# A change to a kernel

A Trainium2 kernel in raw Bass. Each change is traced through the code before it is run; then its result is given, and at the end why.

## The inputs

From the reference program:

~~~python
D_MODEL = 1024
BATCH = 1
SEQ = 1024
DEPTH = 1
HEAD_DIM = 64
BLOCK_Q = 128
NORM_EPS = 1e-6
NEG_INF = -1e30
ATTN_SCALE = HEAD_DIM ** -0.5
SWA_HEADS = 4
SWA_KV_HEADS = 2
SWA_GROUP = SWA_HEADS // SWA_KV_HEADS
SWA_WINDOW = 128
FOX_HEADS = 4
SB_HEADS = 4
DSA_HEADS = 4
IDX_HEADS = 4
IDX_DIM = 64
IDX_SCALE = IDX_DIM ** -0.5
DSA_TOPK_MAX = 256
T5_BUCKETS = 32
T5_MAX_DISTANCE = 128
T5_HEADS = SWA_HEADS + DSA_HEADS
N_BRANCHES = 4
BRANCH_WIDTH = 4 * HEAD_DIM
N_GROUPS = 4
EXPERTS_PER_GROUP = 8
N_EXPERTS = N_GROUPS * EXPERTS_PER_GROUP
EXPERT_FF = 512
TOP_K_IN_GROUP = 2
MOE_BLOCK = 128
IN_COLS = sum(IN_SPLITS)
kernel_name = 'hybrid_gated_swa_fox_stickbreak_dsa_hmoe'
_drawn_inputs = setup_inputs
def setup_inputs(seed: int = 0) -> dict:
    key = jax.random.key(seed)
    ks = jax.random.split(key, 17)
    f32 = jnp.float32
    nrm = lambda k, shp: jax.random.normal(k, shp, f32)
    return {
        'x': nrm(ks[0], (BATCH, SEQ, D_MODEL)),
        'norm_mix_g': 1.0 + 0.02 * nrm(ks[1], (DEPTH, D_MODEL)),
        'w_in': nrm(ks[2], (DEPTH, D_MODEL, IN_COLS)) * D_MODEL ** -0.5,
        'forget_bias': jax.random.uniform(ks[3], (DEPTH, FOX_HEADS), f32, 1.0, 5.0),
        'attn_sinks': 0.5 * nrm(ks[4], (DEPTH, SWA_HEADS)),
        'qk_gain': 1.0 + 0.02 * nrm(ks[5], (DEPTH, 3, 2, HEAD_DIM)),
        'w_branch': nrm(ks[6], (DEPTH, N_BRANCHES, BRANCH_WIDTH, D_MODEL)) * BRANCH_WIDTH ** -0.5,
        'w_out': nrm(ks[7], (DEPTH, D_MODEL, D_MODEL)) * D_MODEL ** -0.5,
        't5_table': 0.5 * nrm(ks[8], (T5_BUCKETS, T5_HEADS)),
        'norm_ffn_g': 1.0 + 0.02 * nrm(ks[9], (DEPTH, D_MODEL)),
        'w_router_group': nrm(ks[10], (DEPTH, D_MODEL, N_GROUPS)) * D_MODEL ** -0.5,
        'b_router_group': 0.01 * nrm(ks[11], (DEPTH, N_GROUPS)),
        'w_router_expert': nrm(ks[12], (DEPTH, D_MODEL, N_EXPERTS)) * D_MODEL ** -0.5,
        'b_router_expert': 0.01 * nrm(ks[13], (DEPTH, N_EXPERTS)),
        'w_expert_up': nrm(ks[14], (DEPTH, N_EXPERTS, D_MODEL, 2 * EXPERT_FF)) * D_MODEL ** -0.5,
        'w_expert_down': nrm(ks[15], (DEPTH, N_EXPERTS, EXPERT_FF, D_MODEL)) * EXPERT_FF ** -0.5,
    }
def setup_inputs(seed=0):
    import zlib
    import numpy as np
    out = dict(_drawn_inputs(seed))
    spreads = {}
    factors = {'attn_sinks': 200.0, 'qk_gain': 4.021, 'b_router_group': 10.437, 'b_router_expert': 3.004}
    for name, (base, spread) in spreads.items():
        noise = np.random.default_rng([zlib.crc32(name.encode()), seed]).standard_normal(out[name].shape)
        drawn = base * np.exp(spread * noise) if base else spread * noise
        out[name] = jnp.asarray(drawn.astype(out[name].dtype))
    for name, factor in factors.items():
        out[name] = (out[name] * factor).astype(out[name].dtype)
    return out
~~~

## The kernel

This version passes the check below. Parts that the changes do not touch are left out, as marked.

~~~python
from contextlib import ExitStack, contextmanager
import numpy as np
import concourse.bass as bass
from concourse import mybir
ALU = mybir.AluOpType
ACT = mybir.ActivationFunctionType
AX = mybir.AxisListType.X
F32 = mybir.dt.float32
FR = mybir.dt.float32r
BF16 = mybir.dt.bfloat16
I32 = mybir.dt.int32
U32 = mybir.dt.uint32
P = 128
D = 1024
T = 1024
KC = D // P
NT = T // P
HALF = 512
HD = 64
NH = 4
# ... lines 21 to 25 left out
QK_CHUNKS = 17
# ... lines 27 to 29 left out
V_ROW = V_HEADS * (HD + 1)
TOPK = 256
BAND = 2 * P
# ... lines 33 to 36 left out
GROUPS, PER_GROUP, EXPERTS, FF = 4, 8, 32, 512
MAX_BLOCKS = 48
SLOTS = (MAX_BLOCKS + 4) * P
PAIR, RING, RAW = 2, 4, 12
UP_PAIRS, DOWN_PAIRS = KC // PAIR, FF // P // PAIR
PAIRS = UP_PAIRS + DOWN_PAIRS
FOUND = 4
@contextmanager
def semaphores(nc):
    made = []
    def sem(name):
        made.append(nc.alloc_semaphore(name))
        return made[-1]
    yield sem
    nc.clear_and_free_semaphores(made)
    nc.all_engine_barrier()
def next_address(nc):
    return (nc.sbuf_base + 31) // 32 * 32
def multiply(pe, out, lhs, rhs, after_first=None):
    for k, ((a_hi, a_lo), (b_hi, b_lo)) in enumerate(zip(lhs, rhs)):
        pe.matmul(out, a_hi, b_hi, start=(k == 0), stop=False)
        pe.matmul(out, a_hi, b_lo, start=False, stop=False)
        last = pe.matmul(out, a_lo, b_hi, start=False, stop=(k == len(lhs) - 1))
        if k == 0 and after_first is not None:
            after_first()
    return last
# ... lines 63 to 66 left out
def build(nc, a, out):
    def dram(name, shape, dt=F32):
        return nc.dram_tensor(name, shape, dt, kind="Internal").ap()
    qkh = dram("qkh", (QK_CHUNKS * P, T))
    qkl = dram("qkl", (QK_CHUNKS * P, T))
    vtok = dram("vtok", (T, V_ROW))
    gatesT = dram("gatesT", (4 * KC, P, T))
    crow = dram("crow", (2, NH, 4, T))
    t5line = dram("t5line", (2, NH, T5_LINE))
    h2d = dram("h2d", (T, D))
    slots = dram("slots", (SLOTS, 2), I32)
    with ExitStack() as top:
# ... lines 79 to 84 stand in the diff
            sel_at = {i: sum(range(3, i + 1)) for i in range(2, NT)}
            late = mem.enter_context(ExitStack())
            with ExitStack() as early:
                hT = [early.enter_context(nc.sbuf_tensor(f"hT{n}", [P, KC, T], FR)) for n in ("_hi", "_lo")]
                stream = GateStream(nc, early, early.enter_context(semaphores(nc)))
                project(nc, a, ident, hT, stream, selm, sel_at, qkh, qkl, vtok)
                slots_qk = HeadSlots(nc, late, late.enter_context(semaphores(nc)))
# ... lines 92 to 101 stand in the diff
        sb = lambda n, s, d=F32: c.enter_context(nc.sbuf_tensor(n, s, d))
        self.raw = [sb(f"gs_raw{s}", [P, KC * P]) for s in range(3)]
# ... lines 104 to 109 stand in the diff
        self.w_low = sem("gs_w_low")
V_PIECES = 6
GATE_PIECE = V_PIECES + QK_CHUNKS
UNITS = [(i, h) for i in (7, 2, 6, 3, 5, 4) for h in range(NH)]
PICK_PAIRS = ((7, 2), (6, 3), (5, 4))
FIRST_UNIT_CHUNK = 5
EARLY_ROUNDS = (QK_CHUNKS - FIRST_UNIT_CHUNK - 2) + (QK_CHUNKS - FIRST_UNIT_CHUNK - 6)
def project(nc, a, ident, hT, stream, selm, sel_at, qkh, qkl, vtok):
# ... lines 118 to 121 left out
    with ExitStack() as c:
        sb = lambda n, s, d=F32: c.enter_context(nc.sbuf_tensor(n, s, d))
        sem = c.enter_context(semaphores(nc))
        raw, wh, wl = stream.raw, stream.wh, stream.wl
        w_loaded, w_high, w_low = stream.w_loaded, stream.w_high, stream.w_low
# ... lines 127 to 138 left out
        oh, ol = stream.out_parts
# ... lines 140 to 145 left out
        r = xt[0:2]
# ... lines 147 to 153 stand in the diff
        g_loaded = sem("pj_g_loaded")
# ... lines 155 to 174 left out
        rectified = sem("pj_rectified")
# ... lines 176 to 196 left out
        def _(sp):
# ... lines 198 to 201 left out
            def load(p):
                if p >= 3:
                    sp.wait_ge(w_low, p - 2)
                if p < 4:
                    src, n = a["w_v0"][p], 2 * HALF
                elif p < V_PIECES:
                    src, n = a["w_v1"][p - 4], 4 * V1
                elif p < GATE_PIECE:
                    src, n = a["w_qk"][p - V_PIECES], KC * P
                else:
                    src, n = a["w_gate"][p - GATE_PIECE], KC * P
                sp.dma_start(raw[p % 3][:, 0:n], src).then_inc(w_loaded[p % 3], 16)
            def store_v(n):
# ... lines 215 to 217 left out
                sp.dma_start(vtok[t * P:(t + 1) * P, f:f + w], v_stage[n % 2][:, 0:w]).then_inc(v_stored[n % 2], 16)
            def store(k):
                sp.wait_ge(o_low, k + 1)
# ... lines 221 to 229 stand in the diff
            load_x(3)
# ... lines 231 to 276 left out
            def low(p):
                pool.wait_ge(w_high, p + 1)
                hi, lo, src = parts_of(p)
                pool.tensor_tensor(lo, src, hi.bitcast(F32), ALU.subtract).then_inc(w_low, 1)
# ... lines 281 to 462 left out
        def _(pe):
            pe.wait_ge(consts, 6)
            def turn_x(t):
                pe.wait_ge(x_scaled, t + 1)
                if t >= 2:
                    pe.wait_ge(h_low, t - 1)
                for k in range(KC):
                    last = pe.transpose(pt[t % 2][:, k, :], xt[t % 3][:, k * P:(k + 1) * P], ident[:, :])
                last.then_inc(x_turned, 1)
# ... lines 472 to 513 left out
            def v_tile(n, halves, w, between={}):
# ... lines 515 to 519 left out
                for q in range(KC):
# ... lines 521 to 525 left out
                    if q == KC - 1:
# ... lines 527 to 535 stand in the diff
            for n in range(NT, 2 * NT):
# ... lines 537 to 541 left out
            for k in range(2, QK_CHUNKS):
                first = (k - FIRST_UNIT_CHUNK) * 4
# ... lines 544 to 547 left out
                if normed(k - 1):
# ... lines 549 to 554 stand in the diff
        sem = c.enter_context(semaphores(nc))
# ... lines 556 to 569 left out
        go = [sb(f"sg_go{s}", [P, T]) for s in range(2)]
# ... lines 571 to 577 stand in the diff
        lines_made = sem("sg_lines_made")
# ... lines 579 to 591 left out
        gated = sem("sg_gated")
# ... lines 593 to 596 left out
        place = lambda k: (GATE_PIECE + k) % 3
        side = lambda k: (GATE_PIECE + k) % 2
# ... lines 599 to 601 left out
            def load(k):
                sp.wait_ge(w_low, GATE_PIECE + k - 2)
                sp.dma_start(raw[place(k)][:, :], a["w_gate"][k]).then_inc(w_loaded[place(k)], 16)
# ... lines 605 to 639 left out
            def low(k):
                pool.wait_ge(w_high, GATE_PIECE + k + 1)
                w2 = wh[side(k)][:, :, :].rearrange("p k n -> p (k n)")
                pool.tensor_tensor(wl[side(k)][:, :, :].rearrange("p k n -> p (k n)"), raw[place(k)][:, :],
                                   w2.bitcast(F32), ALU.subtract).then_inc(w_low, 1)
# ... lines 645 to 682 left out
        def _(act):
# ... lines 684 to 689 left out
            def high(k):
                act.wait_ge(w_loaded[place(k)], raw_count(k))
                act.wait_ge(gated, k * 2 - 2)
                act.activation(wh[side(k)][:, :, :], raw[place(k)][:, :].rearrange("p (k n) -> p k n", k=KC),
                               ACT.Copy).then_inc(w_high, 1)
            def sigmoid(k):
                for h in range(2):
# ... lines 697 to 703 stand in the diff
                if k + 2 < NG:
# ... lines 705 to 707 left out
        def _(dve):
# ... lines 709 to 770 left out
            dve.wait_ge(tiles_made, 2 + NH)
# ... lines 772 to 784 stand in the diff
                    pe.wait_ge(table_set, 2)
# ... lines 786 to 796 left out
    def __init__(self, sem):
        self.sem, self.n = sem, 0
# ... lines 799 to 803 left out
KINDS = ("sb", "dsa", "swa", "fox")
# ... lines 805 to 817 left out
    def __init__(self, nc, c, sem):
        sb = lambda n, s, d=F32: c.enter_context(nc.sbuf_tensor(n, s, d, side="right"))
        self.parts = {n: [] for n in ("q", "kh", "kl", "qc")}
        self.shared, self.shared_at = [], []
        self.t5 = sb("at_t5", [P, 2 * NH, BAND])
        self.t5_at = nc.sbuf_top
        self.far = sb("at_far", [P, NH])
        self.sink = sb("at_sink", [P, NH])
        self.sink_neg = sb("at_sink_neg", [P, NH])
        self.identb = sb("at_identb", [P, P], BF16)
        self.causal = sb("at_causal", [P, P], BF16)
        self.strict = sb("at_strict", [P, P], BF16)
        self.loaded = [sem(f"at_qk_loaded{s}") for s in range(SLOTS_QK)]
        self.masks_done = sem("at_masks_done")
        self.zeroed = sem("at_zeroed")
        self.add(nc, c, (0, 1))
# ... lines 834 to 845 left out
def load_head(sp, slots, H, qkh, qkl, crow):
# ... lines 847 to 857 left out
    if kind == "fox":
        sp.dma_start(slots.qc[s][0:HD, :].bitcast(F32), q[0]).then_inc(slots.loaded[s], 16)
        sp.dma_start(slots.kl[s][0:HD, :].bitcast(F32), k[1]).then_inc(slots.loaded[s], 16)
        sp.dma_start(slots.qc[s][HD:HD + 4, :].bitcast(F32), crow[0, h]).then_inc(slots.loaded[s], 16)
        sp.dma_start(slots.kl[s][HD:HD + 4, :].bitcast(F32), crow[1, h]).then_inc(slots.loaded[s], 16)
# ... lines 863 to 869 stand in the diff
# ... lines 870 to 885 left out
    ORDER = [branch[kind] for kind in KINDS]
# ... lines 887 to 890 left out
    with ExitStack() as c:
        sb = lambda n, s, d=F32: c.enter_context(nc.sbuf_tensor(n, s, d))
        sem = c.enter_context(semaphores(nc))
# ... lines 894 to 899 left out
        keep_at, keep = [], []
# ... lines 901 to 928 left out
        ROW = 4 * T
# ... lines 930 to 936 left out
            def __init__(self, name, high_at, low_at):
                self.raw = over(f"{name}_raw", [P, T], low_at)
                self.high = over(f"{name}_high", [P, T], high_at, FR)
                self.low = over(f"{name}_low", [P, T], low_at, FR)
# ... lines 941 to 950 left out
# ... lines 951 to 956 stand in the diff
# ... lines 957 to 967 left out
        made = sem("at_made")
        o_low = sem("mg_o_low")
        g_loaded = [sem(f"mg_g_loaded{s}") for s in range(4)]
# ... lines 971 to 974 left out
        gated = sem("mg_gated")
# ... lines 976 to 982 left out
        scaled = sem("or_scaled")
# ... lines 984 to 1019 left out
        def o_parts(g):
            pair, half, _ = groups[g][2]
            H = 2 * pair
# ... lines 1023 to 1026 left out
        def _(sp):
# ... lines 1028 to 1087 left out
            for tile in range(NT):
# ... lines 1089 to 1091 left out
                    load_x(tile + 2)
# ... lines 1093 to 1104 stand in the diff
                pool.tensor_tensor(lo, raw, hi.bitcast(F32), ALU.subtract).then_inc(o_low, 1)
        @block.scalar
        def _(act):
# ... lines 1108 to 1200 left out
        def _(dve):
# ... lines 1202 to 1295 left out
            for n in range(NP):
# ... lines 1297 to 1306 left out
                dve.tensor_tensor(tmp[m % 2], s_ps[n % 2][:, :], gt[n % 4], ALU.mult).then_inc(gated, 1)
                dve.wait_ge(gated, n + 1)
# ... lines 1309 to 1317 stand in the diff
            wo_lo(4)
# ... lines 1319 to 1361 left out
        def _(pe):
# ... lines 1363 to 1508 left out
            turn_x2(LAST, KC // 2, KC, NT + 1)
# ... lines 1510 to 1528 stand in the diff
    src = view[e] if isinstance(e, int) else view[bass.ds(e, 1)].rearrange("a p k f -> p (a k) f")
    sp.dma_start(ring.raw[slot][:, :, :], src[:, k:k + PAIR, :]).then_inc(ring.w_loaded[slot], 16)
def split_high(act, ring, slot, r):
    act.activation(ring.wh[r][:, :, :], ring.raw[slot][:, :, :], ACT.Copy).then_inc(ring.w_high, 1)
# ... lines 1533 to 1535 left out
def route_and_experts(nc, a, ident, lg, eblk, pairs, slots, h2d, out, ring, landed):
    with ExitStack() as c:
        sb = lambda n, s, d=F32: c.enter_context(nc.sbuf_tensor(n, s, d))
        sem = c.enter_context(semaphores(nc))
# ... lines 1540 to 1544 left out
        goh = sb("rt_goh", [P, NT, GROUPS])
# ... lines 1546 to 1553 left out
        eoh = [sb(f"rt_eoh{k}", E8) for k in range(2)]
# ... lines 1555 to 1557 left out
        full = sb("rt_full", [P, 2, NT, EXPERTS], BF16)
        ones = sb("rt_ones", [P, P], BF16)
        before = sb("rt_before", [P, P], BF16)
        steps = sb("rt_steps", [P, NT])
# ... lines 1562 to 1564 left out
        base = sb("rt_base", [P, EXPERTS])
# ... lines 1566 to 1570 left out
        spot = sb("rt_spot", [P, P], BF16)
# ... lines 1572 to 1577 stand in the diff
        halfc = sb("rt_halfc", [1, MAX_BLOCKS // 2])
        evens = sb("rt_evens", [1, MAX_BLOCKS // 2])
        empty = sb("rt_empty", [P, SLOTS // P, 2], I32)
        FC = FF // P
        wh, wl = ring.wh, ring.wl
        w_loaded, w_high, w_low, used = ring.w_loaded, ring.w_high, ring.w_low, ring.used
        ids_x = [sb(f"ex_ids_x{s}", [P, 2], I32) for s in range(2)]
        ids_o = [sb(f"ex_ids_o{s}", [P, 2], I32) for s in range(2)]
        xg = [sb(f"ex_xg{s}", [P, D]) for s in range(2)]
        xa = [sb(f"ex_xa{s}", [P, D]) for s in range(2)]
        xh = [sb(f"ex_xh{s}", [P, KC, P], FR) for s in range(2)]
        xl = [sb(f"ex_xl{s}", [P, KC, P], FR) for s in range(2)]
        gl = sb("ex_gl", [P, FF])
        act_ = sb("ex_act", [P, FF])
        ah = sb("ex_ah", [P, FC, P], FR)
        al = sb("ex_al", [P, FC, P], FR)
        xp = c.enter_context(nc.psum_tensor("ex_xp", [P, KC, P], F32))
        gp = c.enter_context(nc.psum_tensor("ex_gp", [P, FF], F32))
        upp = c.enter_context(nc.psum_tensor("ex_upp", [P, FF], F32))
        ap_ = c.enter_context(nc.psum_tensor("ex_ap", [P, FC, P], F32))
        yp = c.enter_context(nc.psum_tensor("ex_yp", [P, D], F32))
# ... lines 1599 to 1601 left out
        slot = xa[1][:, 768:1024].rearrange("p (t e) -> p t e", t=NT)
        at_spot = [xa[0][:, k * HALF:(k + 1) * HALF].bitcast(BF16).rearrange("p (t s) -> p t s", t=NT) for k in range(2)]
        cmp = xa[1][:, 512:768].rearrange("p (e t) -> p e t", e=EXPERTS)
        ranks = yp[:, 0:NT * EXPERTS].rearrange("p (t e) -> p t e", t=NT)
# ... lines 1606 to 1608 left out
        zeroed = sem("rt_zeroed")
# ... lines 1610 to 1621 left out
        ids_o_loaded = [sem(f"ex_ids_o_loaded{s}") for s in range(2)]
        gathered = [sem(f"ex_gathered{s}") for s in range(2)]
        scattered = [sem(f"ex_scattered{s}") for s in range(2)]
# ... lines 1625 to 1631 left out
        a_turned = sem("ex_a_turned")
# ... lines 1633 to 1638 stand in the diff
        trips = lambda eng: eng.value_load(pairs[0:1, 0:1], min_val=EXPERTS // 2 - 1, max_val=MAX_BLOCKS // 2 - 1)
# ... lines 1640 to 1660 stand in the diff
                    if j == UP_PAIRS:
                        e = expert(b)
                    sp.wait_ge(w_low, position(b, j) - RAW + 1)
                    load_pair(sp, a, ring, place(s, j), e, j)
# ... lines 1665 to 1672 left out
        def _(dve):
# ... lines 1674 to 1676 left out
            def step(ins):
                done[0] += 1
                ins.then_inc(d, 1)
                dve.wait_ge(d, done[0])
# ... lines 1681 to 1686 left out
            def first_max(oh, scores, top, rank, work, k):
                step(dve.tensor_tensor(work, scores, bc(top, [P, NT, k]), ALU.is_equal))
                step(dve.tensor_tensor(work, work, rank.unsqueeze(1).to_broadcast([P, NT, k]), ALU.mult))
# ... lines 1690 to 1698 stand in the diff
            marks["group"] = done[0]
# ... lines 1700 to 1716 left out
            step(dve.tensor_tensor(cmp, count[:, :].unsqueeze(2).to_broadcast(S),
                                   steps[:, :].unsqueeze(1).to_broadcast(S), ALU.is_gt))
# ... lines 1719 to 1727 stand in the diff
                for k in range(2):
# ... lines 1729 to 1731 left out
            def number_tokens(b):
                dve.wait_ge(ids_summed, b + 1)
                dve.tensor_scalar(found[:, b:b + 1], ids_ps[:, b, 0:1], ids_ps[:, b, 1:2], float(T), ALU.add,
                                  ALU.add).then_inc(ids_ready, 1)
            def find_next(b):
                step(dve.tensor_scalar(shifted[:, :, :], posf[:, :, :], -float(b * P), None, ALU.add))
                dve.wait_ge(ids_ready, b)
                find(b, shifted)
# ... lines 1740 to 1745 stand in the diff
                                   evens[:, :], ALU.is_gt))
# ... lines 1747 to 1764 left out
            def low(b, s, j, skipped=0):
                dve.wait_ge(w_high, position(b, j) + 1 - skipped)
                split_low(dve, ring, place(s, j), place(s, j) % RING)
            def x_lo(b, s):
                dve.wait_ge(x_high, b + 1)
                dve.tensor_tensor(xl[s][:, :, :], xp[:, :, :], xh[s][:, :, :].bitcast(F32), ALU.subtract).then_inc(x_low, 1)
            def gate_up(b, last_up):
# ... lines 1772 to 1780 stand in the diff
            low_in_route(IN_ROUTE[2])
# ... lines 1782 to 1792 stand in the diff
            n = trips(dve)
# ... lines 1794 to 1805 left out
            low(n * 2, 0, 3)
# ... lines 1807 to 1816 stand in the diff
                ins.then_inc(consts, 1)
            F = dict(allow_small_or_imprecise_dtypes=True)
            const(pool.iota(rank4[:, :], pattern=[[-1, GROUPS]], base=GROUPS, channel_multiplier=0, **F))
# ... lines 1820 to 1840 stand in the diff
            pool.sem_inc(ring.w_loaded[0], 16)
            pool.sem_inc(ring.w_loaded[1], 16)
# ... lines 1843 to 1919 left out
        def _(act):
            act.sem_inc(ring.w_high, FIRST)
            act.preload_act_table_set("natural_log_exp_and_others")
            def high_in_route(p):
                act.wait_ge(ring.w_loaded[p], 16)
# ... lines 1925 to 1935 stand in the diff
                act.wait_ge(used, position(b, j) - RING + 1)
                split_high(act, ring, place(s, j), place(s, j) % RING)
            def loads(it, s):
                return it * 16 + 16 + 16 * s
            def x_hi(b, s):
                act.wait_ge(x_turned, b + 1)
                act.activation(xh[s][:, :, :], xp[:, :, :], ACT.Copy).then_inc(x_high, 1)
# ... lines 1943 to 1951 stand in the diff
                act.wait_ge(used, last_down)
                act.activation(xa[s][:, :], yp[:, :], ACT.Copy, scale=ids_o[s][:, 1:2].bitcast(F32)).then_inc(scaled, 1)
# ... lines 1954 to 1974 left out
            high(n * 2, 0, 3, loads(n, 0))
# ... lines 1976 to 1989 stand in the diff
            flat = lambda ap: ap.rearrange("p t e -> p (t e)")
            pe.wait_ge(consts, CONSTS)
# ... lines 1992 to 2003 left out
            def sum_ids(b):
                for k in range(2):
                    pe.wait_ge(d, marks["at_spot", b, k])
                    for t in range(NT):
                        last = pe.matmul(ids_ps[:, b, :], at_spot[k][:, t, :], number[:, t, :],
                                         start=(k == 0 and t == 0), stop=(k == 1 and t == NT - 1))
                last.then_inc(ids_summed, 1)
            sum_ids(0)
            pe.wait_ge(d, marks["ebcol"])
# ... lines 2013 to 2021 stand in the diff
                    pe.wait_ge(x_low, b)
                for k in range(KC):
                    last = pe.transpose(xp[:, k, :], xg[s][:, k * P:(k + 1) * P], ident[:, :])
                last.then_inc(x_turned, 1)
# ... lines 2026 to 2038 left out
            def up(b, s, first, r0, between=None):
# ... lines 2040 to 2042 left out
                for j in range(UP_PAIRS):
                    pe.wait_ge(w_low, first + j + 1)
# ... lines 2045 to 2062 stand in the diff
            pe.wait_ge(planned, 1)
            n = trips(pe)
            with pe.Fori(0, n) as it:
                for s in range(2):
                    b = it * 2 + s
                    up(b + 1, 1 - s, position(b, 0), place(s, 0), lambda j: turn_x(b + 2, s, it * 16 + 32) if j == 1 else None)
# ... lines 2069 to 2077 stand in the diff
    w = np.asarray(inputs["w_in"])[0]
    rows = lambda m: np.ascontiguousarray(m.reshape(-1, P, m.shape[-1]).transpose(1, 0, 2))
    zeros = lambda n: np.zeros((D, n), w.dtype)
    cols = [w[:, i_k:i_k + 64], w[:, f_g:f_g + 4], zeros(28), w[:, i_w:i_w + 4], zeros(28), w[:, i_q:i_q + 256],
# ... lines 2082 to 2132 left out
~~~

## The check

Each version is built for the chip and then run in the instruction-level simulator with its race detector on. The run must end, and the outputs must be finite and agree with the reference within bounds. A version can fail by a data race, a semaphore race, a deadlock, NaN or inf, wrong values, a read of memory that it has not written, or a refusal by the build. The simulator fills memory that was never written with NaN and refuses most reads of bytes that still belong to an earlier tile. The race detector takes semaphore waits and drains, with what follows from them, as order. Queue order serves between TensorE's matmuls and transposes, except in the row-tile case below; on another engine it does not order a compute instruction's write after an earlier compute instruction's read, whatever the distance. It also counts as data races, when nothing orders them, two engines on one PSUM bank and 32-partition quadrant, reads included; two matmuls from different row tiles of one tiling mode into one bank and quadrant; and two Pool instructions in which different Q7 cores both read or both write the same 16 partitions, the cores being counted from each operand's start partition. A wait on an engine's compute instruction covers its earlier compute instructions. Most reads of SBUF or PSUM bytes last written under another tensor's name are refused, padding included.

## Change 1, to the kernel above

~~~diff
--- before.py
+++ after.py
@@ -79,6 +79,7 @@
         ident = top.enter_context(nc.sbuf_tensor("ident", [P, P], F32))
         lg = top.enter_context(nc.sbuf_tensor("lg", [P, NT, 36], F32))
         sem = top.enter_context(semaphores(nc))
+        ring = WeightRing(nc, sem, next_address(nc))
         landed = [[sem(f"{name}_stored{s}") for s in range(2)] for name in ("x2", "h2")]
         with ExitStack() as mem:
             selm = mem.enter_context(nc.sbuf_tensor("selm", [P, sum(range(3, NT + 1)), P], F32))
@@ -92,10 +93,10 @@
                 select_and_gate(nc, a, hT, stream, slots_qk, selm, sel_at, qkh, qkl, gatesT, crow, t5line)
             oh_at = next_address(nc)
             oh, ol = [mem.enter_context(nc.sbuf_tensor(f"o{n}", [P, KC, T], FR)) for n in ("_hi", "_lo")]
-            mix(nc, a, ident, lg, slots_qk, selm, sel_at, oh_at, oh, ol, qkh, qkl, vtok, crow, gatesT, out, h2d, landed)
+            mix(nc, a, ident, lg, slots_qk, selm, sel_at, oh_at, oh, ol, qkh, qkl, vtok, crow, gatesT, out, h2d, landed, ring)
+        ring.add_parts(nc, top)
         eblk = top.enter_context(nc.sbuf_tensor("eblk", [1, MAX_BLOCKS + 2], I32))
         pairs = top.enter_context(nc.sbuf_tensor("pairs", [1, 1], I32))
-        ring = weight_ring(nc, top)
         route_and_experts(nc, a, ident, lg, eblk, pairs, slots, h2d, out, ring, landed)
 class GateStream:
     def __init__(self, nc, c, sem):
@@ -104,6 +105,7 @@
         self.wh = [sb(f"gs_wh{s}", [P, KC, P], FR) for s in range(2)]
         self.wl = [sb(f"gs_wl{s}", [P, KC, P], FR) for s in range(2)]
         self.out_parts = [sb(f"gs_out{part}", [P, T], FR) for part in ("_hi", "_lo")]
+        self.banks = [c.enter_context(nc.psum_tensor(f"gs_banks{s}", [P, KC, P], F32)) for s in range(2)]
         self.w_loaded = [sem(f"gs_w_loaded{s}") for s in range(3)]
         self.stored = sem("gs_stored")
         self.w_high = sem("gs_w_high")
@@ -147,7 +149,7 @@
         vh1 = iq[:, 0:2, :].rearrange("p a t -> p (a t)")[:, 0:KC * V1].rearrange("p (k n) -> p k n", k=KC)
         vl1 = iq[:, 2:4, :].rearrange("p a t -> p (a t)")[:, 0:KC * V1].rearrange("p (k n) -> p k n", k=KC)
         ps = [[c.enter_context(nc.psum_tensor(f"pj_ps{s}{h}", [P, HALF], F32)) for h in range(2)] for s in range(2)]
-        pt = [c.enter_context(nc.psum_tensor(f"pj_pt{s}", [P, KC, P], F32)) for s in range(2)]
+        pt = stream.banks
         si = pt[0][:, :, :].rearrange("p k n -> p (k n)")
         nps = [pt[1][:, 4 * h:4 * h + 4, :].rearrange("p k n -> p (k n)") for h in range(2)]
         x_loaded = [sem(f"pj_x_loaded{s}") for s in range(3)]
@@ -221,9 +223,9 @@
                 for o, t in zip(outs, (oh, ol)):
                     sp.dma_start(o[k], t[:, :].bitcast(F32)).then_inc(stored, 16)
             load_x(0)
+            sp.dma_start(g[:, :], a["norm_mix_g"].to_broadcast([P, D])).then_inc(g_loaded, 16)
+            load(0)
             load_x(1)
-            load(0)
-            sp.dma_start(g[:, :], a["norm_mix_g"].to_broadcast([P, D])).then_inc(g_loaded, 16)
             load_x(2)
             load(1)
             load(2)
@@ -527,9 +529,9 @@
                         last.then_inc(v_multiplied, 1)
                     if q in between:
                         turn_x(between[q])
-            for t in range(3):
-                turn_x(t)
-            turns = [{1: 3, 5: 4}, {1: 5, 5: 6}, {1: 7}]
+            turn_x(0)
+            turn_x(1)
+            turns = [{1: 2, 5: 3}, {1: 4, 5: 5}, {1: 6, 5: 7}]
             for n in range(NT):
                 v_tile(n, (vh, vl), HALF, turns[n] if n < len(turns) else {})
             pe.wait_ge(w_low, V_PIECES)
@@ -549,6 +551,13 @@
                     hooks[0][2] = lambda k=k: means(k - 1)
                 for h in range(2):
                     half(k, h, hooks[h])
+            pe.wait_ge(w_low, GATE_PIECE + 1)
+            pe.wait_ge(rectified, len(UNITS))
+            side = GATE_PIECE % 2
+            for h in range(2):
+                cols = slice(h * HALF, (h + 1) * HALF)
+                multiply(pe, si[:, cols], [(wh[side][:, q, :], wl[side][:, q, :]) for q in range(KC)],
+                         [(hT[0][:, q, cols], hT[1][:, q, cols]) for q in range(KC)])
 def select_and_gate(nc, a, hT, stream, slots, selm, sel_at, qkh, qkl, gatesT, crow, t5line):
     with ExitStack() as c:
         sb = lambda n, s, d=F32: c.enter_context(nc.sbuf_tensor(n, s, d))
@@ -571,7 +580,7 @@
         raw, wh, wl = stream.raw, stream.wh, stream.wl
         w_loaded, w_high, w_low = stream.w_loaded, stream.w_high, stream.w_low
         tp = [c.enter_context(nc.psum_tensor(f"sg_tp{s}", [P, HALF], F32)) for s in range(4)]
-        gp = [[c.enter_context(nc.psum_tensor(f"sg_gp{s}{h}", [P, HALF], F32)) for h in range(2)] for s in range(2)]
+        gp = [[stream.banks[s][:, 4 * h:4 * h + 4, :].rearrange("p k n -> p (k n)") for h in range(2)] for s in range(2)]
         fg_loaded = sem("sg_fg_loaded")
         small_loaded = sem("sg_small_loaded")
         table_set = sem("sg_table_set")
@@ -697,7 +706,7 @@
                     act.wait_ge(gated, k * 2 + h + 1)
                     if h == 0 and k >= 2:
                         act.wait_ge(g_stored[k % 2], 16 * (k // 2))
-                    act.activation(go[k % 2][:, h * HALF:(h + 1) * HALF], gp[k % 2][h][:, :],
+                    act.activation(go[k % 2][:, h * HALF:(h + 1) * HALF], gp[k % 2][h],
                                    ACT.Sigmoid).then_inc(sigmoided, 1)
             act.preload_act_table_set("sigmoid_and_others")
             for k in range(NG):
@@ -772,13 +781,16 @@
             dve.wait_ge(sink_done, 1)
         @block.tensor
         def _(pe):
+            pe.sem_inc(gated, 2)
             for k in range(NG):
                 pe.wait_ge(w_low, GATE_PIECE + k + 1)
                 for h in range(2):
+                    if k == 0:
+                        continue
                     if k >= 2:
                         pe.wait_ge(sigmoided, k * 2 + h - 3)
                     cols = slice(h * HALF, (h + 1) * HALF)
-                    multiply(pe, gp[k % 2][h][:, :], [(wh[side(k)][:, q, :], wl[side(k)][:, q, :]) for q in range(KC)],
+                    multiply(pe, gp[k % 2][h], [(wh[side(k)][:, q, :], wl[side(k)][:, q, :]) for q in range(KC)],
                              [(hT[0][:, q, cols], hT[1][:, q, cols]) for q in range(KC)]).then_inc(gated, 1)
                 if k == 0:
                     pe.wait_ge(small_loaded, 32)
@@ -863,7 +875,7 @@
 def loads_of(H):
     s = H % SLOTS_QK
     return 16 * sum(8 if HEADS[n][0] == "fox" else 6 for n in range(s, H + 1, SLOTS_QK))
-def mix(nc, a, ident, lg, slots, selm, sel_at, oh_at, oh, ol, qkh, qkl, vtok, crow, gatesT, out, h2d, landed):
+def mix(nc, a, ident, lg, slots, selm, sel_at, oh_at, oh, ol, qkh, qkl, vtok, crow, gatesT, out, h2d, landed, ring):
     kind_of = lambda u: HEADS[ATT_UNITS[u][0]][0]
     keys = lambda u: (near_blocks if kind_of(u) == "swa" else all_blocks)(ATT_UNITS[u][1])
     N = len(ATT_UNITS)
@@ -951,6 +963,8 @@
         wr = over("or_wr", [P, KC, P], oh_at + 7 * ROW)
         hT = [over(f"or_hT{s}", [P, KC, P], oh_at + (8 + s) * ROW) for s in range(2)]
         g = in_oh("or_g", 10)
+        assert ring.raw_at[IN_ROUTE[1]] + 2 * ROW <= oh_at
+        assert oh_at + 11 * ROW <= ring.raw_at[IN_ROUTE[2]] and ring.raw_at[IN_ROUTE[3]] + 2 * ROW <= oh_at + 2 * KC * ROW
         yp = [t_all[:, :, :, :].rearrange("p s b n -> p (s b n)"), o_all[:, :, :].rearrange("p s n -> p (s n)")]
         tp = s_ps[0]
         lp = [s_ps[1][:, s * HALF:s * HALF + P] for s in range(2)]
@@ -1093,12 +1107,15 @@
                 sp.dma_start(tiles(out)[tile], x2[s][:, :]).then_inc(x2_stored[s], 16)
                 sp.wait_ge(h2_made, tile + 1)
                 sp.dma_start(tiles(h2d)[tile], h2[s][:, :]).then_inc(h2_stored[s], 16)
+                if 1 <= tile <= len(IN_ROUTE):
+                    load_pair(sp, a, ring, IN_ROUTE[tile - 1], 0, tile - 1)
         @block.gpsimd
         def _(pool):
+            for s in range(2):
+                pool.memset(keep[s][:, T:T + 1], 1.0).then_inc(made, 1)
+            pool.wait_ge(made, 2)
             slots.zero(pool, (2, 3))
             pool.wait_ge(slots.zeroed, 8)
-            for s in range(2):
-                pool.memset(keep[s][:, T:T + 1], 1.0).then_inc(made, 1)
             for n in o_group.values():
                 after_group(pool, copied, n)
                 hi, lo, raw = o_parts(n)
@@ -1309,9 +1326,9 @@
                 if m:
                     dve.wait_ge(added, m)
                 dve.tensor_tensor(total, total, tmp[m % 2], ALU.add).then_inc(added, 1)
-                if j == 2 and 2 <= k + 1 < KC:
+                if j == 1 and 2 <= k + 1 < KC:
                     wb_lo(k + 1)
-                if j == 1 and k in (2, 4, 6):
+                if j == 2 and k in (2, 4, 6):
                     wo_lo(k // 2)
                 if j == 2 and k == KC - 1:
                     parts(0, 0, KC - 1)
@@ -1510,19 +1527,24 @@
             route(LAST, 0, KC // 2, NT)
             route(LAST, KC // 2, KC, NT + 1)
 class WeightRing:
-    def __init__(self, nc, c, sem):
-        sb = lambda n, s, d=F32: c.enter_context(nc.sbuf_tensor(n, s, d))
-        self.raw = [sb(f"ex_raw{g}", [P, PAIR, D]) for g in range(RAW)]
-        self.wh = [sb(f"ex_wh{r}", [P, PAIR, D], FR) for r in range(RING)]
-        self.wl = [sb(f"ex_wl{r}", [P, PAIR, D], FR) for r in range(RING)]
+    ORDER = (2, 3, 0, 1, 6, 7, 8, 9, 4, 5, 10, 11)
+    def __init__(self, nc, sem, base):
+        size = PAIR * D * 4
+        self.raw_at = {g: base + n * size for n, g in enumerate(self.ORDER)}
+        self.raw = [nc.alloc_sbuf_tensor_at(f"ex_raw{g}", [P, PAIR, D], F32, offset=self.raw_at[g]) for g in range(RAW)]
+        self.base, self.end = base, base + RAW * size
         self.w_loaded = [sem(f"ex_w_loaded{g}") for g in range(RAW)]
         self.w_high = sem("ex_w_high")
         self.w_low = sem("ex_w_low")
         self.used = sem("ex_used")
+    def add_parts(self, nc, c):
+        sb = lambda n, s, d=F32: c.enter_context(nc.sbuf_tensor(n, s, d))
+        assert next_address(nc) == self.base
+        sb("ex_raw_place", [P, (self.end - self.base) // 4])
+        self.wh = [sb(f"ex_wh{r}", [P, PAIR, D], FR) for r in range(RING)]
+        self.wl = [sb(f"ex_wl{r}", [P, PAIR, D], FR) for r in range(RING)]
 FIRST = 2
 IN_ROUTE = (2, 3, 4, 5)
-def weight_ring(nc, top):
-    return WeightRing(nc, top, top.enter_context(semaphores(nc)))
 def load_pair(sp, a, ring, slot, e, j):
     view = a["w_expert_up" if j < UP_PAIRS else "w_expert_down"].rearrange("e (k p) f -> e p k f", p=P)
     k = (j if j < UP_PAIRS else j - UP_PAIRS) * PAIR
@@ -1572,6 +1594,9 @@
         number = sb("rt_number", [P, NT, 2], BF16)
         bcol = sb("rt_bcol", [P, 1])
         stride = sb("rt_stride", [P, EXPERTS])
+        own = sb("rt_own", [P, 1])
+        first = sb("rt_first", [P, EXPERTS])
+        to_end = sb("rt_to_end", [P, EXPERTS])
         bcmp = sb("rt_bcmp", [P, EXPERTS])
         ebcol = sb("rt_ebcol", [P, 1])
         half = sb("rt_half", [1, 1])
@@ -1633,6 +1658,7 @@
         a_high = sem("ex_a_high")
         a_low = sem("ex_a_low")
         scaled = sem("ex_scaled")
+        last_made = sem("ex_last_made")
         nobody = sem("ex_nobody")
         block = c.enter_context(nc.Block())
         sv = slots.rearrange("(b p) a -> b p a", p=P)
@@ -1640,21 +1666,18 @@
         position = lambda b, j: (b + 1) * PAIRS + j
         place = lambda s, j: ((s + 1) % 2 * PAIRS + j) % RAW
         SKIPPED = UP_PAIRS
-        CONSTS = 14
+        CONSTS = 16
         marks = {}
         @block.sync
         def _(sp):
-            for j in IN_ROUTE:
-                load_pair(sp, a, ring, j, 0, j - FIRST)
             for j in range(UP_PAIRS, PAIRS):
                 load_pair(sp, a, ring, PAIRS + j, 0, j)
+            for j in range(UP_PAIRS):
+                load_pair(sp, a, ring, place(0, j), 1, j)
             sp.wait_ge(planned, 1)
             sp.wait_ge(gathered[0], 16)
             n = trips(sp)
             expert = lambda b: sp.value_load(eblk[0:1, bass.ds(b, 1)], min_val=0, max_val=EXPERTS - 1)
-            e = expert(1)
-            for j in range(UP_PAIRS):
-                load_pair(sp, a, ring, place(0, j), e, j)
             def step(b, s):
                 e = expert(b + 1)
                 for j in range(PAIRS):
@@ -1690,9 +1713,9 @@
                 step(dve.tensor_reduce(peak[:, :, :], work, AX, ALU.max))
                 step(dve.tensor_tensor(oh, work, bc(peak[:, :, :], [P, NT, k]), ALU.is_equal))
             def spread(k):
-                step(dve.tensor_tensor(full[:, k, :, :].rearrange("p t (j q) -> p t j q", q=GROUPS),
-                                       eoh[k][:, :, :].unsqueeze(3).to_broadcast([P, NT, PER_GROUP, GROUPS]),
-                                       goh[:, :, :].unsqueeze(2).to_broadcast([P, NT, PER_GROUP, GROUPS]), ALU.mult))
+                step(dve.tensor_tensor(full[:, k, :, :].rearrange("p t (q j) -> p t q j", q=GROUPS),
+                                       eoh[k][:, :, :].unsqueeze(2).to_broadcast(QJ),
+                                       goh[:, :, :].unsqueeze(3).to_broadcast(QJ), ALU.mult))
             dve.wait_ge(consts, 2)
             step(dve.tensor_reduce(m0[:, :, :], g, AX, ALU.max))
             step(dve.tensor_tensor(gs[:, :, :], g, bc(m0[:, :, :], G4), ALU.subtract))
@@ -1719,9 +1742,12 @@
             step(dve.tensor_reduce(nblk[:, :].unsqueeze(2), cmp, AX, ALU.add))
             step(dve.tensor_tensor_scan(bend[:, :], nblk[:, :], nblk[:, :], 0.0, ALU.add, ALU.max))
             step(dve.tensor_tensor(base[:, :], bend[:, :], nblk[:, :], ALU.subtract))
+            step(dve.scalar_tensor_tensor(base[:, :], base[:, :], float(P), to_end[:, :], ALU.mult, ALU.add))
             dve.wait_ge(ranked, 1)
-            step(dve.scalar_tensor_tensor(slot, base[:, :].unsqueeze(1).to_broadcast([P, NT, EXPERTS]), float(P), ranks,
-                                          ALU.mult, ALU.add))
+            E = [P, NT, EXPERTS]
+            step(dve.scalar_tensor_tensor(slot, ranks, P - 0.5, base[:, :].unsqueeze(1).to_broadcast(E), ALU.is_ge, ALU.mult))
+            step(dve.tensor_tensor(slot, slot, ranks, ALU.add))
+            step(dve.tensor_tensor(slot, slot, first[:, :].unsqueeze(1).to_broadcast(E), ALU.add))
             step(dve.tensor_tensor(prod, full[:, :, :, :], slot.unsqueeze(1).to_broadcast([P, 2, NT, EXPERTS]), ALU.mult))
             step(dve.tensor_reduce(posf[:, :, :].unsqueeze(3), prod, AX, ALU.add))
             def find(b, positions):
@@ -1740,6 +1766,7 @@
             find(0, posf)
             step(dve.scalar_tensor_tensor(bcmp[:, :], bend[:, :], bcol[:, 0:1], stride[:, :], ALU.is_le, ALU.mult))
             step(dve.tensor_reduce(ebcol[:, :], bcmp[:, :], AX, ALU.add))
+            step(dve.tensor_tensor(ebcol[:, :], ebcol[:, :], own[:, :], ALU.add))
             marks["ebcol"] = done[0]
             number_tokens(0)
             step(dve.tensor_tensor(halfc[:, :], bend[0:1, EXPERTS - 1:EXPERTS].to_broadcast([1, MAX_BLOCKS // 2]),
@@ -1772,9 +1799,9 @@
                 dve.wait_ge(silu_done, b + 1)
                 dve.wait_ge(used, last_up)
                 dve.tensor_tensor(act_[:, :], upp[:, :], gl[:, :], ALU.mult).then_inc(act_made, 1)
-            def a_lo(b):
+            def a_lo(b, high=ah, low=al):
                 dve.wait_ge(a_high, b + 1)
-                dve.tensor_tensor(al[:, :, :], ap_[:, :, :], ah[:, :, :].bitcast(F32), ALU.subtract).then_inc(a_low, 1)
+                dve.tensor_tensor(low[:, 0:FC, :], ap_[:, :, :], high[:, 0:FC, :].bitcast(F32), ALU.subtract).then_inc(a_low, 1)
             low_in_route(IN_ROUTE[0])
             low_in_route(IN_ROUTE[1])
             x_lo(0, 0)
@@ -1782,11 +1809,11 @@
             find_next(2)
             low_in_route(IN_ROUTE[3])
             number_tokens(2)
+            find_next(3)
             x_lo(1, 1)
-            find_next(3)
-            number_tokens(3)
             low(0, 0, 0)
             gate_up(0, position(0, 0))
+            number_tokens(3)
             low(0, 0, 1)
             low(0, 0, 2)
             dve.wait_ge(planned, 1)
@@ -1807,10 +1834,10 @@
             a_lo(n * 2)
             low(n * 2, 0, 4)
             low(n * 2, 0, 5)
+            low(n * 2 + 1, 1, UP_PAIRS, SKIPPED)
             gate_up(n * 2 + 1, position(n * 2, UP_PAIRS))
-            for j in range(UP_PAIRS, PAIRS):
-                low(n * 2 + 1, 1, j, SKIPPED)
-            a_lo(n * 2 + 1)
+            low(n * 2 + 1, 1, UP_PAIRS + 1, SKIPPED)
+            a_lo(n * 2 + 1, xh[0], xl[0])
         @block.gpsimd
         def _(pool):
             def const(ins):
@@ -1820,21 +1847,24 @@
             const(pool.iota(rank8[:, :], pattern=[[-1, PER_GROUP]], base=PER_GROUP, channel_multiplier=0, **F))
             pool.memset(before[:, :], 1.0).then_inc(zeroed, 1)
             pool.iota(steps[:, :], pattern=[[P, NT]], base=0, channel_multiplier=0, **F).then_inc(zeroed, 1)
-            pool.memset(stride[:, :], float(PER_GROUP)).then_inc(zeroed, 1)
+            pool.memset(stride[:, :], 1.0).then_inc(zeroed, 1)
+            pool.iota(own[:, :], pattern=[[0, 1]], base=0, channel_multiplier=1, **F).then_inc(zeroed, 1)
             pool.memset(empty[:, :, :], T).then_inc(zeroed, 1)
-            pool.wait_ge(zeroed, 4)
+            pool.wait_ge(zeroed, 5)
             const(pool.affine_select(out=before[:, :], in_=before[:, :], compare_op=ALU.is_gt, fill=0.0, base=0,
                                      pattern=[[1, P]], channel_multiplier=-1))
             const(pool.memset(ones[:, :], 1.0))
-            const(pool.memset(steps[:, 0:1], -1.0))
-            const(pool.memset(stride[:, :].rearrange("p (j q) -> p j q", q=GROUPS)[:, 0:PER_GROUP - 1, GROUPS - 1],
-                              1.0 - PER_GROUP * (GROUPS - 1)))
+            const(pool.memset(steps[:, 0:1], 4.0 * T))
+            const(pool.affine_select(out=own[:, :], in_=own[:, :], compare_op=ALU.is_ge, fill=0.0, base=EXPERTS - 1,
+                                     pattern=[[0, 1]], channel_multiplier=-1))
+            const(pool.iota(first[:, :], pattern=[[P, EXPERTS]], base=0, channel_multiplier=0, **F))
+            const(pool.iota(to_end[:, :], pattern=[[-P, EXPERTS]], base=(EXPERTS - 1) * P, channel_multiplier=0, **F))
             const(pool.memset(stride[:, EXPERTS - 1:EXPERTS], 0.0))
             const(pool.iota(number[:, :, 0], pattern=[[0, NT]], base=-P, channel_multiplier=1, **F))
             const(pool.iota(number[:, :, 1], pattern=[[P, NT]], base=P - T, channel_multiplier=0, **F))
             const(pool.iota(spot[:, :], pattern=[[1, P]], base=0, channel_multiplier=0, **F))
-            const(pool.iota(bcol[:, :], pattern=[[0, 1]], base=0, channel_multiplier=1, **F))
-            const(pool.iota(evens[:, :], pattern=[[2, MAX_BLOCKS // 2]], base=0, channel_multiplier=0, **F))
+            const(pool.iota(bcol[:, :], pattern=[[0, 1]], base=-EXPERTS, channel_multiplier=1, **F))
+            const(pool.iota(evens[:, :], pattern=[[2, MAX_BLOCKS // 2]], base=-EXPERTS, channel_multiplier=0, **F))
             for q in range(2):
                 const(pool.iota(entry[:, q, :, 0], pattern=[[P, NT]], base=0, channel_multiplier=1))
             pool.dma_start(slots.rearrange("(p n) a -> p n a", p=P), empty[:, :, :]).then_inc(emptied, 16)
@@ -1925,11 +1955,11 @@
                 split_high(act, ring, p, p % RING)
             act.wait_ge(d, marks["group"])
             act.activation(gsc[:, :, :], gs[:, :, :], ACT.Exp).then_inc(e_done, 1)
-            high_in_route(IN_ROUTE[0])
+            for p in IN_ROUTE[:3]:
+                high_in_route(p)
             act.wait_ge(d, marks["ratio"])
             act.activation(rinv[:, :, :], ratio[:, :, :], ACT.Exp).then_inc(e_done, 1)
-            for p in IN_ROUTE[1:]:
-                high_in_route(p)
+            high_in_route(IN_ROUTE[3])
             act.preload_act_table_set("silu_and_others")
             def high(b, s, j, loads):
                 act.wait_ge(w_loaded[place(s, j)], loads)
@@ -1943,9 +1973,9 @@
             def silu(b):
                 act.wait_ge(g_made, b + 1)
                 act.activation(gl[:, :], gp[:, :], ACT.Silu).then_inc(silu_done, 1)
-            def a_hi(b):
+            def a_hi(b, high=ah):
                 act.wait_ge(a_turned, b + 1)
-                act.activation(ah[:, :, :], ap_[:, :, :], ACT.Copy).then_inc(a_high, 1)
+                act.activation(high[:, 0:FC, :], ap_[:, :, :], ACT.Copy).then_inc(a_high, 1)
             def scale(b, s, it, last_down):
                 act.wait_ge(ids_o_loaded[s], it * 16 + 16)
                 act.wait_ge(scattered[s], it * 16 + 16)
@@ -1976,14 +2006,22 @@
             a_hi(n * 2)
             high(n * 2, 0, 4, loads(n, 0))
             high(n * 2, 0, 5, loads(n, 0))
+            def last_high(j):
+                act.wait_ge(w_loaded[place(1, j)], loads(n, 1))
+                act.wait_ge(used, position(n * 2, j - 1))
+                split_high(act, ring, place(1, j), place(1, j) % RING)
+            last_high(UP_PAIRS)
             silu(n * 2 + 1)
+            last_high(UP_PAIRS + 1)
+            a_hi(n * 2 + 1, xh[0])
             scale(n * 2, 0, n, position(n * 2, PAIRS))
-            for j in range(UP_PAIRS, PAIRS):
-                act.wait_ge(w_loaded[place(1, j)], loads(n, 1))
-                act.wait_ge(used, position(n * 2, j))
-                split_high(act, ring, place(1, j), place(1, j) % RING)
-            a_hi(n * 2 + 1)
-            scale(n * 2 + 1, 1, n, position(n * 2 + 1, PAIRS) - SKIPPED)
+            act.wait_ge(ids_o_loaded[1], n * 16 + 16)
+            act.wait_ge(scattered[1], n * 16 + 16)
+            for h, bank in enumerate((gp, upp)):
+                act.wait_ge(last_made, h + 1)
+                last = act.activation(xa[1][:, h * HALF:(h + 1) * HALF], bank[:, :], ACT.Copy,
+                                      scale=ids_o[1][:, 1:2].bitcast(F32))
+            last.then_inc(scaled, 1)
         @block.tensor
         def _(pe):
             pe.sem_inc(ring.used, FIRST)
@@ -2013,9 +2051,13 @@
             pe.matmul(row, ebcol[:, :], ident[:, :], start=True, stop=True).then_inc(row_made, 1)
             sum_ids(1)
             def between(j):
+                if j == 0:
+                    sum_ids(2)
                 if j == 1:
                     turn_x(1, 1, 16)
-                    sum_ids(2)
+            def keep_busy(n):
+                for _ in range(n):
+                    pe.matmul(gp[:, :], ones[:, :], full[:, :, :, :].rearrange("p k t e -> p (k t e)"), start=True, stop=True)
             def turn_x(b, s, gathers):
                 pe.wait_ge(gathered[s], gathers)
                 if not isinstance(b, int) or b > 0:
@@ -2045,18 +2087,22 @@
                     products((r0 + j) % RING, (gp[:, :], upp[:, :]), (xh[s], xl[s]), j * PAIR, j, j == UP_PAIRS - 1, g_made)
                     if between is not None:
                         between(j)
-            def down(b, s, skipped=0):
+            def down(b, s, between=None):
                 pe.wait_ge(a_low, b + 1)
                 pe.wait_ge(scaled, b + 1)
                 for j in range(UP_PAIRS, PAIRS):
-                    pe.wait_ge(w_low, position(b, j) + 1 - skipped)
+                    pe.wait_ge(w_low, position(b, j) + 1)
                     products(place(s, j) % RING, (yp[:, 0:HALF], yp[:, HALF:D]), (ah, al), (j - UP_PAIRS) * PAIR, j, j == PAIRS - 1)
+                    if between is not None:
+                        between(j)
             def turn_a(b):
                 pe.wait_ge(act_made, b + 1)
                 for k in range(FC):
                     last = pe.transpose(ap_[:, k, :], act_[:, k * P:(k + 1) * P], ident[:, :])
                 last.then_inc(a_turned, 1)
+            keep_busy(6)
             turn_x(0, 0, 16)
+            keep_busy(5)
             up(0, 0, FIRST, FIRST, between)
             sum_ids(3)
             turn_a(0)
@@ -2069,9 +2115,19 @@
                     down(b, s)
                     turn_a(b + 1)
             up(n * 2 + 1, 1, position(n * 2, 0), place(0, 0))
-            down(n * 2, 0)
-            turn_a(n * 2 + 1)
-            down(n * 2 + 1, 1, SKIPPED)
+            down(n * 2, 0, lambda j: turn_a(n * 2 + 1) if j == UP_PAIRS else None)
+            pe.wait_ge(a_low, n * 2 + 2)
+            pe.wait_ge(w_low, position(n * 2 + 1, UP_PAIRS) + 1 - SKIPPED)
+            for h, bank in enumerate((gp[:, :], upp[:, :])):
+                cols = slice(h * HALF, (h + 1) * HALF)
+                for k in range(FC):
+                    if (h, k) == (0, PAIR):
+                        pe.wait_ge(w_low, position(n * 2 + 1, UP_PAIRS + 1) + 1 - SKIPPED)
+                    r = place(1, UP_PAIRS + k // PAIR) % RING
+                    pe.matmul(bank, xh[0][:, k, :], wh[r][:, k % PAIR, cols], start=(k == 0), stop=False)
+                    pe.matmul(bank, xh[0][:, k, :], wl[r][:, k % PAIR, cols], start=False, stop=False)
+                    last = pe.matmul(bank, xl[0][:, k, :], wh[r][:, k % PAIR, cols], start=False, stop=(k == FC - 1))
+                last.then_inc(last_made, 1)
 def lay_out(inputs):
     offs = np.cumsum([0, 256, 128, 128, 256, 256, 256, 4, 256, 256, 256, 256, 64, 64, 256, 64, 4, 4096])
     (a_q, a_k, a_v, f_q, f_k, f_v, f_g, s_q, s_k, s_v, d_q, d_k, d_v, i_q, i_k, i_w, gates) = offs[:-1]
~~~

### Trace

1. The hunks in order.
 - `build`: `ring` gets its semaphores and fixed raw addresses early; `add_parts` comes after `mix`.
 - `GateStream.banks`: four PSUM banks, shared by `project` and `select_and_gate` (`pt`, `si`, `nps`, `gp`).
 - `project`: load order of `g`, weight 0 and x 1; `turn_x` schedule; gate 0 multiplied at the end into `si`.
 - `select_and_gate`: `pe.sem_inc(gated, 2)`, and k = 0 is skipped.
 - `mix`: asserts, four `load_pair` calls, `keep` memsets first, `wb_lo`/`wo_lo` swapped.
 - `WeightRing`: new slot order.
 - Route: `own`, `first`, `to_end`, new numbering, `CONSTS`, SP order, `find_next(3)`/`number_tokens(3)`, ACT splits, `keep_busy`.
 - Tail: last block through `xh[0]`, `xl[0]`, `gp`, `upp`, `last_made`.

2. Ring addresses. One slot is 2*1024*4 = 8192 B. `selm` has 33*512 = 16896 B, so `oh_at` = base+16896. Slots 2 and 3 lie at +0 and +8192, and 8192+8192 = 16384 <= 16896. Slots 4 and 5 lie at +65536 and +73728. 16896+11*4096 = 61952 <= 65536, and 81920 <= 16896+65536 = 82432. Both asserts hold. `next_address(nc) == self.base` holds because `mem` is closed and only semaphores came between. `ex_raw_place` is never written, so it takes no bytes from the raw names.

3. Do the loads in `mix` overwrite live data? They follow `sp.wait_ge(h2_made, tile + 1)` with tile 1..4, slots 2..5, pairs j = 0..3, expert 0, the same data as before. The printed output-stage tensors `or_wr`, `or_hT`, `or_g` occupy rows 7 to 10, below slot 4. Other overlays on the `selm` bytes are left out. ACT still waits `w_loaded[p]` for 16, and those semaphores are not cleared with `mix`.

4. Route loads at block start: slots 10, 11 at +80K and slots 6..9 at +32K..+64K. Could a pending `x2` or `h2` store still read these bytes? The old immediate slots 2..5 and 10, 11 covered about +16K..+48K and +80K..+96K. The newly immediate part is +48K..+64K, rows 7.9 to 11.9: end of `or_wr`, `or_hT`, `or_g`, none of them a store source in a printed line. The homes of `x2` and `h2` are unseen.

5. PSUM in the first phases: 4 banks `banks` + 4 `ps`, then 4 + 4 `tp`, so eight each. `gp[0][h]` is `si[:, cols]`, the same tensor. The new multiply waits `w_low >= 24` and `rectified >= 24`. Is piece 23 split within `project`? In select, `high(k)` waits `gated >= 2k-2` under `k + 2 < NG`, which fits pieces 0 and 1 being split earlier; the exact lines are left out. The side is 23 % 2 = 1 in both places. The block end separates the products from `sem_inc(gated, 2)`, and `high(2)` needs 2. Sigmoid 0 reads a finished bank.

6. x turns: `turn_x(2)` runs in tile 0 after q = 1 and needs `h_low` 1. `turn_x(3)` after q = 5 needs `h_low` 2, fed by turn 1. Tile 3 needs turn 3, long issued; turn 7 comes in tile 2. The vector and scalar order around it is unseen, as are the `wb_lo` buffers. The `keep` memsets wait for nothing, so `made >= 2` is always reached.

7. Constants: rank4, rank8, before, ones, steps, own, first, to_end, stride, number twice, spot, bcol, evens, entry twice = 16. `zeroed` gets 5: before, steps, stride, own, empty. PE waits `CONSTS` before its first route product. `count` needs sums across partitions; if these come from PE, as `ones` suggests, reading `to_end` is ordered too. Its producing line is left out.

8. Numbering. `steps[0]` = 4096 never counts, so nblk = max(ceil(count/128)-1, 0). Rank 127: 127 >= 127.5 is false, slot = e*128+127. Rank 128: slot = 128 + e*128 + base*128 + (31-e)*128 = (32+base)*128. Right. `full` as (q j) gives expert q*8+j. `QJ` is defined in left-out lines, and its name fits [P, NT, GROUPS, PER_GROUP]. Operands: only `ranks` is in PSUM, one per instruction.

9. Block to expert: for b < 32, `bcol` = b-32 is negative, so no `bend` counts and `own` = b. For b >= 32, `own` = 0 and the count of `bend <= b-32` over e 0..30 is the expert, at most 31. With 2048 assignments, extras <= 15, so at most 47 blocks. `evens` = 2i-32 gives ceil((32+extras)/2), from 16 to 24, within the trip bounds. Hard-coding expert 1 for block 1 is therefore right.

10. Start of the route: `sum_ids(2)` after j = 0 needs `find_next(2)`, which DVE reaches without later PE work. `number_tokens(2)` needs that sum. `find_next(3)` waits `ids_ready`, so the fourth sum comes after the previous reading. `number_tokens(3)` now follows `gate_up(0)`, which releases `turn_a(0)`. Does `ids_ps` share a bank with `ap_`? xp 2, gp 1, upp 1, ap_ 1, yp 2 make seven banks; one is spare, but the home of `ids_ps` is left out.

11. `keep_busy` writes `gp` without a wait. Shapes: `ones` [128,128] and `full` 512 columns in bf16, one bank, legal. Whether `row`, counts or `ids_ps` live in `gp` cannot be seen; those lines are left out. The scalar splits of slots 2, 3, 4 fill `wh` 2, 3, 0 for the first time, so no earlier reader stands in the way.

12. Space grows by about 32+128+128 B. The total cannot be formed.

13. Tail, Q = position(2n,0). Previous users of `wh` 0 and 1 are Q+2 and Q+3. `last_high(4)` waits `used >= Q+3`, `last_high(5)` waits Q+4: both exact. Low waits `w_high` Q+7 and Q+8, PE waits `w_low` Q+7 and Q+8. Cycle? ACT: last_high(4), silu, last_high(5), a_hi. DVE: low, gate_up (`used >= Q+4`, after the up products), low, a_lo. PE: up, down j = 4, turn_a, down j = 5. Each has its feeder earlier; no cycle.

14. `xh[0]` was last read by `up(2n, 0)`, before the turn that a_hi waits on. `turn_a` rewrites `ap_` after `a_low >= 2n+1`. `gp` and `upp` are rewritten after `a_low >= 2n+2`, which follows silu through `a_high`, and gate_up in DVE order. The final copies wait `last_made` 1 and 2; the first reads `gp` while PE writes `upp`, another bank. Weights: r = 0 for k 0, 1 and r = 1 for k 2, 3, matching the down pairs. `scaled` rises by one, on the second copy, which covers the first.

15. Weighing: no printed line gives a fault. The riskiest new access is the final product into `gp`/`upp`, closed by `pe.wait_ge(a_low, n * 2 + 2)`. Remaining doubt sits in unseen bank homes for `ids_ps` and `row`, and in overlays under the early loads; those would appear as a data race or a refused read. The forecast is a pass.

Verdict before the run: it passes the check (chance of passing: 75 in 100).

### Result

The version passed the check.

## Why change 1 passed

A near version read memory that it had not written, or went out of bounds:

~~~text
RuntimeError: Attempt to read data for psum tensor sg_gp00 (id: 11) accessed memory that's potentially conflicting with
  - pj_pt0 (line 151, 
~~~

From that version to this one (the hunks that bear on the fault; 6 others are left out):

~~~diff
--- before.py
+++ after.py
@@ -106,4 +106,5 @@
         self.wl = [sb(f"gs_wl{s}", [P, KC, P], FR) for s in range(2)]
         self.out_parts = [sb(f"gs_out{part}", [P, T], FR) for part in ("_hi", "_lo")]
+        self.banks = [c.enter_context(nc.psum_tensor(f"gs_banks{s}", [P, KC, P], F32)) for s in range(2)]
         self.w_loaded = [sem(f"gs_w_loaded{s}") for s in range(3)]
         self.stored = sem("gs_stored")
@@ -149,5 +150,5 @@
         vl1 = iq[:, 2:4, :].rearrange("p a t -> p (a t)")[:, 0:KC * V1].rearrange("p (k n) -> p k n", k=KC)
         ps = [[c.enter_context(nc.psum_tensor(f"pj_ps{s}{h}", [P, HALF], F32)) for h in range(2)] for s in range(2)]
-        pt = [c.enter_context(nc.psum_tensor(f"pj_pt{s}", [P, KC, P], F32)) for s in range(2)]
+        pt = stream.banks
         si = pt[0][:, :, :].rearrange("p k n -> p (k n)")
         nps = [pt[1][:, 4 * h:4 * h + 4, :].rearrange("p k n -> p (k n)") for h in range(2)]
@@ -580,5 +581,5 @@
         w_loaded, w_high, w_low = stream.w_loaded, stream.w_high, stream.w_low
         tp = [c.enter_context(nc.psum_tensor(f"sg_tp{s}", [P, HALF], F32)) for s in range(4)]
-        gp = [[c.enter_context(nc.psum_tensor(f"sg_gp{s}{h}", [P, HALF], F32)) for h in range(2)] for s in range(2)]
+        gp = [[stream.banks[s][:, 4 * h:4 * h + 4, :].rearrange("p k n -> p (k n)") for h in range(2)] for s in range(2)]
         fg_loaded = sem("sg_fg_loaded")
         small_loaded = sem("sg_small_loaded")
@@ -706,5 +707,5 @@
                     if h == 0 and k >= 2:
                         act.wait_ge(g_stored[k % 2], 16 * (k // 2))
-                    act.activation(go[k % 2][:, h * HALF:(h + 1) * HALF], gp[k % 2][h][:, :],
+                    act.activation(go[k % 2][:, h * HALF:(h + 1) * HALF], gp[k % 2][h],
                                    ACT.Sigmoid).then_inc(sigmoided, 1)
             act.preload_act_table_set("sigmoid_and_others")
@@ -790,5 +791,5 @@
                         pe.wait_ge(sigmoided, k * 2 + h - 3)
                     cols = slice(h * HALF, (h + 1) * HALF)
-                    multiply(pe, gp[k % 2][h][:, :], [(wh[side(k)][:, q, :], wl[side(k)][:, q, :]) for q in range(KC)],
+                    multiply(pe, gp[k % 2][h], [(wh[side(k)][:, q, :], wl[side(k)][:, q, :]) for q in range(KC)],
                              [(hT[0][:, q, cols], hT[1][:, q, cols]) for q in range(KC)]).then_inc(gated, 1)
                 if k == 0:
~~~

The easiest place to break is gate 0. Its product is now made at the end of `project`, in `multiply(pe, si[:, cols], ...)`, but is first read in `select_and_gate` by the sigmoid from `gp[k % 2][h]`. The skip at `k == 0` leaves the `project` product as the only writer.

The check states the deciding rule: most reads of bytes last written under another tensor's name are refused. The near version wrote through `pj_pt0` and read through a fresh `sg_gp00`; the message names both. It had four one-bank `ps` tensors before `pt`, and four one-bank `tp` tensors before `gp`, so both names likely fell on the same banks. The bytes would then have been right and only the name wrong; on a chip this is not run.

Here `self.banks` belongs to `GateStream`, which outlives `project`. `pt = stream.banks` makes `si` a view of `banks[0]`, and `gp` takes views `[:, 4 * h:4 * h + 4, :]` of the same tensors. Each `gp[0][h]` is thus exactly `si[:, cols]`, one 512-column bank, under one name. PSUM still adds up: 4 banks plus 4 of `ps`, then plus 4 of `tp`. `pe.sem_inc(gated, 2)` stands in for the two skipped increments.

The trace in hindsight. The forecast was right. Step 5 decided it: "the same tensor", with eight banks in each phase. It did not state the naming rule, and step 15 ranked the tail product as riskiest instead.

Step 9 is false in "from 16 to 24, within the trip bounds". `trips` allows `EXPERTS // 2 - 1` = 15 to `MAX_BLOCKS // 2 - 1` = 23, so 24 lies outside; likely one less is stored, in left-out lines.

Steps 3, 4, 5, 6, 7, 8, 10 and 11 rested partly on left-out lines. The pass settles for this simulator run the doubts over `ids_ps`, `row`, the overlays under early loads, the `x2`/`h2` homes, and the early split of gate piece 0.

To carry over. When a PSUM product is moved into an earlier phase than its reader, check that writer and reader use one tensor that lives across both phases, since most reads of bytes last written under another tensor's name are refused by this check, even at equal addresses.
